# A change to a kernel

A Trainium2 kernel in raw Bass. Each change is traced through the code before it is run; then its result is given, and at the end why.

## The inputs

From the reference program:

~~~python
D_MODEL = 1024
BATCH = 1
SEQ = 512
DEPTH = 2
N_MIXERS = 2
N_A = (DEPTH + N_MIXERS - 1) // N_MIXERS
N_B = DEPTH // N_MIXERS
RWKV_HEAD = 64
RWKV_HEADS = D_MODEL // RWKV_HEAD
D_DECAY_LORA = max(32, int(round(1.8 * D_MODEL ** 0.5 / 32)) * 32)
D_AAA_LORA = max(32, int(round(1.8 * D_MODEL ** 0.5 / 32)) * 32)
D_MV_LORA = max(32, int(round(1.3 * D_MODEL ** 0.5 / 32)) * 32)
D_GATE_LORA = max(32, int(round(0.6 * D_MODEL ** 0.8 / 32)) * 32)
GN_EPS = RWKV_HEAD * 1e-5
ATT_HEADS = 16
ATT_HEAD_DIM = D_MODEL // ATT_HEADS
KV_LATENT = 128
IDX_HEADS = 8
IDX_DIM = 64
TOPK_MAX = 256
TOPK_DIV = 4
Q_BLOCK = 128
DSA_PROJ = ATT_HEADS * ATT_HEAD_DIM + KV_LATENT + IDX_HEADS * IDX_DIM + IDX_DIM + IDX_HEADS
REL_BUCKETS = 32
REL_MAX_DIST = 128
FFN_HIDDEN = -(-8 * D_MODEL // (3 * 256)) * 256
DEEPNORM_ALPHA = (2 * DEPTH) ** 0.25
DEEPNORM_BETA = (8 * DEPTH) ** -0.25
LN_EPS = 1e-5
DEPTH_2 = 1
HEAD_DIM = 64
N_HEADS_NSA = 8
N_KV_NSA = 2
N_HEADS_FOX = 8
def setup_inputs(seed=0):
    out = dict(first_inputs(seed))
    for name, value in second_inputs(seed + 1).items():
        if name != "x":
            out[name + "_2"] = value
    return out
def setup_inputs(seed=0):
    import zlib
    import numpy as np
    out = dict(_drawn_inputs(seed))
    spreads = {}
    factors = {'rwkv_w1': 8.0,
     'rwkv_w2': 8.0,
     'rwkv_a1': 4.354,
     'rwkv_a2': 4.32,
     'rwkv_k_k': 8.0,
     'rwkv_k_a': 6.0,
     'rwkv_lnx_g': 8.0,
     'rwkv_lnx_b': 5.192,
     'dsa_kv_norm': 6.871,
     'q_norm_nsa_2': 4.349,
     'k_norm_cmp_2': 7.334,
     'k_norm_slc_2': 7.906,
     'k_norm_win_2': 7.759,
     'cmp_pos_k_2': 8.0,
     'cmp_pos_v_2': 5.118,
     'q_norm_fox_2': 3.458,
     'k_norm_fox_2': 3.029,
     'ffn2_norm_2': 4.147,
     'ple_gate_norm_2': 26.316,
     'ple_norm_2': 10.834}
    for name, (base, spread) in spreads.items():
        noise = np.random.default_rng([zlib.crc32(name.encode()), seed]).standard_normal(out[name].shape)
        drawn = base * np.exp(spread * noise) if base else spread * noise
        out[name] = jnp.asarray(drawn.astype(out[name].dtype))
    for name, factor in factors.items():
        out[name] = (out[name] * factor).astype(out[name].dtype)
    return out
~~~

## The kernel

This version passes the check below. Parts that the changes do not touch are left out, as marked.

~~~python
import math
from contextlib import ExitStack
import numpy as np
import concourse.bass as bass
from concourse import mybir
P = 128
T = 512
D = 1024
KT = D // P
HID = 2816
HT = HID // P
CH = 64
NCH = T // CH
HD = 64
QT = T // P
# ... lines 16 to 20 left out
NCMP = 31
CMP_L = 32
CMP_S = 16
# ... lines 24 to 28 left out
AX = mybir.AxisListType
def columns(*parts):
    at, out = 0, {}
    for name, width in parts:
        out[name] = (at, width)
        at += width
    out["all"] = (0, at)
# ... lines 36 to 47 stand in the diff
        self.index = {n: k + 1 for k, n in enumerate(self.names)}
        assert len(self.index) == len(self.names)
    def enter(self, eng):
        eng.sem_inc(self.sem, len(self.names))
    def step(self, name):
        assert self.names[self.next % len(self.names)] == name, (self.names[self.next % len(self.names)], name)
        self.next += 1
        return self.sem, 1
    def __call__(self, name, turn=0, before=0):
        return self.sem, turn * len(self.names) + (len(self.names) * (1 - before) + self.index[name])
# ... lines 58 to 60 left out
    def step(self):
        return self.sem, 1
    def unit(self, turn, s, u):
        return self.sem, turn * 4 + (2 * s + u + 1)
    def __call__(self, s, turn, before=0):
        return self.sem, turn * 4 + (2 * s + 2 - 4 * before)
def build(nc, d):
    ctx = ExitStack()
    with ctx:
        def sem(name):
            return ctx.enter_context(nc.semaphore(name))
        def keep(name, shape, scope=ctx, dtype=F32):
            return scope.enter_context(nc.sbuf_tensor(name, shape, dtype))
# ... lines 74 to 76 left out
        def reached(who, name, turn=0):
            return who(name, turn)
# ... lines 79 to 81 left out
        vec = keep("vectors", [P, VC["all"][1]])
# ... lines 83 to 85 left out
        ps = ctx.enter_context(nc.psum_tensor("psum", [P, 8, T], F32))
# ... lines 87 to 90 left out
        def vcol(name, k=0):
            a = VC[name][0] + k
            return vec[:, a:a + 1]
# ... lines 94 to 113 left out
        def wtile(s, k, rows=P, width=P, at=0):
            return slot[s][0:rows, at + k * width:at + (k + 1) * width]
        def row(name, k):
            return d[name][bass.ds(k, 1), :, :].rearrange("a p n -> (a p) n")
        def mm(out, lhsT, rhs, start=True, stop=True):
            return nc.tensor.matmul(out, lhsT, rhs, start=start, stop=stop)
# ... lines 120 to 141 left out
        def modulation():
# ... lines 143 to 145 left out
            ready = sem("modulation_ready")
# ... lines 147 to 155 left out
            def act(act):
                act_done.enter(act)
                act.dma_start(vec[:, :], d["vectors"][:, :]).then_inc(tables_in, 16)
# ... lines 159 to 161 left out
                nc.scalar.activation(cond, cond, ACT.Silu).then_inc(*act_done.step("cond"))
            def dve(dve):
# ... lines 164 to 171 left out
                nc.vector.tensor_tensor(mods[:, 0:ADA_FIRST], inner[:, :], vec[:, a:a + ADA_FIRST], ALU.add).then_inc(
# ... lines 173 to 178 left out
        def time_mix_inputs(scope, hin, mods_ready):
# ... lines 180 to 185 left out
            zeroed = sem("gate_rows_zeroed")
# ... lines 187 to 238 left out
        def recurrence(scope, h, xs, lora, mix_pe, mix_act, mix_dve):
# ... lines 240 to 246 left out
            pairs = {n: keep(n + "_pairs", [P, NCH, P], scope) for n in ("a", "b", "k", "r", "Nab", "Nak", "XT")}
# ... lines 248 to 263 left out
            MEAN, SUM, RSTD, STD = range(4)
            fl = {n: flat[n][:, :] for n in flat}
# ... lines 266 to 269 left out
            PE = (["v tok", "Nab", "Nrb", "Nak", "Nrk", "X0"]
# ... lines 271 to 275 left out
            AC = ["v tok", "g", "X0", "Y1", "a tok", "Y2", "Nak v", "Y3", "Y4", "Y5", "F0", "F1", "y sq", "y std", "y gn"]
            DV = (["pv", "bonus", "Nab", "Nrb", "Nak", "Nrk"]
# ... lines 278 to 285 left out
            zeroed = sem("pairs_zeroed")
# ... lines 287 to 303 left out
            def rows(t, hh):
# ... lines 305 to 476 left out
            def dve(dve):
# ... lines 478 to 483 left out
                tt, ts, stt = nc.vector.tensor_tensor, nc.vector.tensor_scalar, nc.vector.scalar_tensor_tensor
# ... lines 485 to 501 left out
                    nc.vector.tensor_copy(pv[:, 0:LG], vec[:, bass.ds(p * 7 + VC["pair"][0], LG)]).then_inc(*in_dve.step("pv"))
# ... lines 503 to 511 left out
                    nc.vector.tensor_tensor_scan(fl["cum"], cmask("reset"), fl["sig"], 0.0, ALU.mult, ALU.add).then_inc(*in_dve.step("cum"))
# ... lines 513 to 542 left out
                    nc.vector.tensor_copy(pv[:, LG:LB + 1], vec[:, bass.ds(i * 7 + (VC["pair"][0] + LG), 2)]).then_inc(*dve_done.step("pv"))
# ... lines 544 to 792 left out
        def project(name, stream, sources, ready, factor, x_ready=()):
# ... lines 794 to 840 left out
        def layer_norm(name, scope, layer, half_layer, ready, following):
            parts = following and isinstance(following[3], tuple)
            full = keep(f"{name}_in", [P, 2, T], scope) if parts else None
            mean, std, rstd = (keep(f"{name}_{n}", [P, T], scope) for n in ("mean", "std", "rstd"))
            sq = keep(f"{name}_sq", [P, 2, T], scope)
            col = (layer * 2 + half_layer) * KT
            pe_done = steps(f"{name}_pe", ["sum"] + [f"sq{j}" for j in range(KT)])
            act_done = steps(f"{name}_act", ["mean"] + [f"sq{j}" for j in range(KT)] + ["std"]
                          + [f"{n}{j}" for j in range(KT) for n in (["shift", "in", "hi"] if parts else ["shift", "in"] if following else ["shift"])])
            dve_done = steps(f"{name}_dve", [f"centred{j}" for j in range(KT)] + ["rstd"] + [f"scaled{j}" for j in range(KT)]
                             + [f"lo{j}" for j in range(KT) if parts])
# ... lines 852 to 861 left out
            def act(act):
# ... lines 863 to 872 left out
                for j in range(KT):
                    act.wait_ge(*dve_done(f"scaled{j}"))
                    nc.scalar.activation(x[:, j, :], x[:, j, :], ACT.Identity, bias=vcol("ln_b", col + j)).then_inc(*act_done.step(f"shift{j}"))
                    if following:
# ... lines 877 to 880 left out
                        nc.scalar.activation(full[:, j % 2, :] if parts else to[:, j, :], x[:, j, :], ACT.Identity,
                                             bias=mod(l, sh, j), scale=mod(l, sc, j)).then_inc(*act_done.step(f"in{j}"))
# ... lines 883 to 913 left out
        def rms_norm(name, scope, source, ready, gains, out):
# ... lines 915 to 917 left out
            std, rstd = (keep(f"{name}_{m}", [P, T], scope) for m in ("std", "rstd"))
            sq = keep(f"{name}_sq", [P, 2, T], scope)
            pe_done = steps(f"{name}_pe", [f"sq{j}" for j in range(n)])
            act_done = steps(f"{name}_act", [f"sq{j}" for j in range(n)] + ["std"] + [f"hi{j}" for j in range(n) if parts])
            dve_done = steps(f"{name}_dve", ["rstd"] + [m for j in range(n + 1) for m in
                                                        [f"out{j}"] * (j < n) + [f"lo{j - 1}"] * (parts and j >= 1)])
# ... lines 924 to 971 left out
        def gated(name, split, scope, source, hid, ready):
# ... lines 973 to 1003 left out
            def act(act):
                act_done.enter(act)
                def hidden(i, s):
# ... lines 1007 to 1133 left out
        def feed_forward(name, scope, source, ready, factor, x_ready=()):
            split = Split(f"{name}_weights", scope)
            hid = parts_of(f"{name}_hidden", scope, HT)
# ... lines 1137 to 1139 left out
        def attend(name, scope, turns, work, out, ready, before, zero_first=()):
# ... lines 1141 to 1146 left out
            MAX, SUM, INV = range(3)
# ... lines 1148 to 1194 left out
            def act(act):
                S["act"].enter(act)
                with act.Fori(0, turns) as i:
                    before["act"][1](act, i, S)
                    for what, n in a_order:
                        w = work[n]["w"]
                        if what == "exp":
                            act.wait_ge(*S["dve"](f"neg{n}", i))
                            act.wait_ge(*earlier("T", n, 3, i))
                            ins = nc.scalar.activation(probs[:, n % 3, 0:w], sx[:, n % 3, 0:w], ACT.Exp,
                                                       bias=stat[:, MAX, n % 4:n % 4 + 1], accum_out=stat[:, SUM, n % 4:n % 4 + 1])
# ... lines 1206 to 1243 left out
        def sparse_attention(scope, h, branch, out):
            cb = keep("const_attention_1", [P, CB["all"][1]], scope)
            def cc(name):
                return const(name, cb, CB)
# ... lines 1248 to 1257 left out
            small_in, zeroed, rows_out = sem("rel_bias_in"), sem("index_queries_zeroed"), sem("bias_rows_out")
# ... lines 1259 to 1329 left out
            def act(act):
# ... lines 1331 to 1336 left out
                def index_queries(m):
# ... lines 1338 to 1341 left out
                    for hh, ab in ((0, "a"), (1, "b")):
                        r = slice(hh * HD, (hh + 1) * HD)
                        nc.scalar.activation(qi[r, m % 2, hh, :], ps[r, 4 + m % 2, :], ACT.Copy).then_inc(*act_done.step(f"qi{m}{ab}"))
                index_queries(0)
                act.wait_ge(*pe_done("ckv sq"))
                nc.scalar.activation(tmp[:, 1, :], ps[:, 3, :], ACT.Sqrt, bias=const("rms_eps"), scale=1.0 / P).then_inc(*act_done.step("ckv std"))
                act.wait_ge(*pe_done("bias"))
                nc.scalar.activation(brow[:, T:BIAS_LEN], ps[0:16, 1, 0:P], ACT.Copy)
                nc.scalar.activation(brow[:, 0:T], ps[0:16, 0, :], ACT.Copy).then_inc(*act_done.step("bias"))
                for t, (m, hh, q) in enumerate(todo):
                    w = (q + 1) * P
                    act.wait_ge(*pe_done(f"score{t}"))
                    if t >= 2:
                        act.wait_ge(*dve_done(f"add{t - 2}"))
# ... lines 1356 to 1358 left out
            def dve(dve):
# ... lines 1360 to 1363 left out
                nc.vector.tensor_scalar(wts[:, :, :], ps[:, 2, 0:QT * IH].rearrange("p (q h) -> p q h", h=IH),
                                                   IH ** -0.5 * HD ** -0.5, None, ALU.mult).then_inc(*dve_done.step("widx"))
                dve.wait_ge(*act_done("ckv std"))
                nc.vector.reciprocal(tmp[:, 1, :], tmp[:, 1, :]).then_inc(*dve_done.step("ckv rstd"))
                dve.wait_ge(*dve_done("ckv rstd"))
                nc.vector.scalar_tensor_tensor(ckv[:, :], ps[:, 0, :], vcol("kv_norm"), tmp[:, 1, :], ALU.mult, ALU.mult).then_inc(*dve_done.step("ckv"))
                for t, (m, hh, q) in enumerate(todo):
# ... lines 1371 to 1375 left out
                    else:
                        dve.wait_ge(*dve_done(f"add{t - QT + 1}"))
                        ins = nc.vector.scalar_tensor_tensor(score[:, q, 0:w], rel[:, t % 2, 0:w], weight, score[:, q, 0:w],
                                                             ALU.mult, ALU.add)
                    ins.then_inc(*dve_done.step(f"add{t}"))
                dve.wait_ge(att_in, 16)
                dve.wait_ge(*dve_done(f"add{NI - 1}"))
                for q in range(1, QT):
                    own = score[:, q, q * P:(q + 1) * P]
                    nc.vector.tensor_tensor(own, own, cc("causal")[:, T - P:T], ALU.add).then_inc(*dve_done.step(f"causal{q}"))
                dve.wait_ge(*dve_done(f"causal{QT - 1}"))
# ... lines 1387 to 1396 left out
                dve.wait_ge(*topk_done(f"take{QT - 1}", TOPK // 8 - 1))
# ... lines 1398 to 1403 left out
            vals = keep("dsa_values", [P, QT, P], scope)
# ... lines 1405 to 1417 left out
            def before_pe(pe, i, S):
# ... lines 1419 to 1428 left out
                mm(ps[:, 6, :], wtile(0, KT), qs[:, :]).then_inc(*S["pe"].step("lat0"))
                pe.wait_ge(*S["dve"]("v", i))
                mm(ps[:, 7, :], wtile(0, KT + 1), qs[:, :]).then_inc(*S["pe"].step("lat1"))
                pe.wait_ge(*S["act"]("lat1", i))
                pe.wait_ge(hank_in, i * 16 + 16)
            def before_act(act, i, S):
                act.wait_ge(*S["pe"]("q", i))
                nc.scalar.activation(qs[:, :], ps[:, 6, :], ACT.Copy, scale=HD ** -0.5).then_inc(*S["act"].step("q"))
                for hh in range(2):
                    act.wait_ge(*S["pe"](f"lat{hh}", i))
                    nc.scalar.activation(qz[:, hh, :], ps[:, 6 + hh, :], ACT.Copy).then_inc(*S["act"].step(f"lat{hh}"))
            def before_dve(dve, i, S):
                dve.wait_ge(*S["pe"]("v", i))
                nc.vector.tensor_copy(vals[:, :, :], ps[:, 7, :].rearrange("p (b n) -> p b n", n=P)).then_inc(*S["dve"].step("v"))
# ... lines 1443 to 1457 left out
            return [(S["act"], "out", N - 1)]
        def mixer_inputs(scope, h, branch):
            t = {}
            def have(name, shape):
                t[name] = keep(name, shape, scope)
                return t[name]
# ... lines 1464 to 1470 stand in the diff
            kcmp, vcmp = have("keys_cmp", [P, P]), have("values_cmp", [P, P])
            with ExitStack() as own:
                raw = keep("keys_raw", [P, 3, T], own)
                sq = keep("keys_sq", [P, 2, T], own)
                rstd = keep("keys_rstd", [P, 2, T], own)
                cos = keep("keys_cos", [P, T], own)
                sin = keep("keys_sin", [P, 3, T], own)
# ... lines 1478 to 1497 stand in the diff
                    sp.wait_ge(*l.vacated())
                    sp.dma_start(l.slot(row(f"mix_{n}", 0)), row(f"mix_{n}", 0)).then_inc(*l.arrival)
                sp.wait_ge(*reached(*branch[0]))
                sp.dma_start(cb[:, :], d["const_attention"][:, :]).then_inc(const_in, 16)
                sp.dma_start(w2[:, :], d["cmp_w2"][:, :]).then_inc(w2_in, 16)
                for n, l in enumerate(cmp_loads):
                    sp.wait_ge(*l.vacated())
                    sp.dma_start(l.slot(row("cmp_w1", n)), row("cmp_w1", n)).then_inc(*l.arrival)
                sp.wait_ge(*dve_done("-cum"))
# ... lines 1507 to 1514 stand in the diff
            def pe(pe):
                pe_done.enter(pe)
                pe.wait_ge(*load_a.arrived())
                for n, (name, bank) in enumerate((("kc", 0), ("vc", 1), ("slc", 2))):
                    for k in range(KT):
                        if n == 0:
                            pe.wait_ge(*reached(*branch[k]))
                        last = mm(ps[:, bank, :], wtile(0, n * KT + k), h[:, k, :], k == 0, k == KT - 1)
                    last.then_inc(*pe_done.step(name))
                at = 3 * KT * P
                for q in range(QT):
                    for k in range(KT):
                        last = mm(ps[:, 3, q * 24:(q + 1) * 24], h[:, k, q * P:(q + 1) * P], wtile(0, k, P, 24, at), k == 0, k == KT - 1)
                last.then_inc(*pe_done.step("gates"))
                for k in range(KT):
                    last = mm(ps[0:8, 4, :], wtile(0, k, P, 8, at + 24 * KT), h[:, k, :], k == 0, k == KT - 1)
                last.then_inc(*pe_done.step("fl"))
                pe.wait_ge(*load_b.arrived())
                for k in range(KT):
                    last = mm(ps[:, 5, :], wtile(1, k), h[:, k, :], k == 0, k == KT - 1)
                last.then_inc(*pe_done.step("win"))
                for q in range(QT):
                    for k in range(KT):
                        last = mm(ps[:, 6 + q // 2, (q % 2) * 256:(q % 2) * 256 + 256], h[:, k, q * P:(q + 1) * P],
# ... lines 1539 to 1568 stand in the diff
                for g in range(2):
                    for m in range(2):
                        last = mm(ps[g * HD:(g + 1) * HD, 0, 0:NCMP], w2[:, m * HD:(m + 1) * HD],
                                  hidden[:, 0, m, g * NCMP:(g + 1) * NCMP], m == 0, m == 1)
                last.then_inc(*pe_done.step("k2"))
# ... lines 1574 to 1580 stand in the diff
                mm(ps[:, 1, 0:NCMP], blockones, csq[:, 0, :]).then_inc(*pe_done.step("k2 sum"))
            def act(act):
                act_done.enter(act)
                a = nc.scalar.activation
# ... lines 1585 to 1594 stand in the diff
                a(sq[:, 1, :], ps[:, 5, :], ACT.Square).then_inc(*act_done.step("win sq"))
                for n, (name, bank) in enumerate((("slc", 3), ("win", 4))):
                    act.wait_ge(*pe_done(f"{name} sum"))
                    a(rstd[:, n, :], ps[:, bank, :], ACT.Sqrt, bias=const("rms_eps"), scale=1.0 / HD).then_inc(*act_done.step(f"{name} std"))
                act.wait_ge(*dve_done("z"))
                a(z[:, 1, :], z[:, 0, :], ACT.Abs).then_inc(*act_done.step("abs"))
                act.wait_ge(*act_done("abs"))
                a(z[:, 2, :], z[:, 1, :], ACT.Exp, scale=-1.0).then_inc(*act_done.step("exp"))
# ... lines 1603 to 1615 stand in the diff
                dve_done.enter(dve)
                tt, ts, stt = nc.vector.tensor_tensor, nc.vector.tensor_scalar, nc.vector.scalar_tensor_tensor
                dve.wait_ge(*pe_done("fl"))
                ts(z[:, 0, :], ps[0:8, 4, :], vcol("b_forget")[0:8, :], None, ALU.add).then_inc(*dve_done.step("z"))
# ... lines 1620 to 1640 stand in the diff
                    dve.wait_ge(*pe_done(f"{name} rot"))
                    tt(sin[:, n, :], ps[:, bank, :], cc("sin"), ALU.mult).then_inc(*dve_done.step(f"{name} sin"))
                    dve.wait_ge(*dve_done(f"{name} sin"))
                    tt(keys[name][:, :], keys[name][:, :], sin[:, n, :], ALU.add).then_inc(*dve_done.step(f"{name} add"))
                dve.wait_ge(*act_done("exp"))
                ts(z[:, 2, :], z[:, 2, :], 1.0, None, ALU.add).then_inc(*dve_done.step("1+e"))
                ts(z[:, 1, :], z[:, 0, :], 0.0, None, ALU.min).then_inc(*dve_done.step("min"))
                dve.wait_ge(*dve_done("min"))
# ... lines 1649 to 1660 stand in the diff
                stt(kcmp[:, 0:NCMP], ps[:, 0, 0:NCMP], vcol("k_cmp"), csq[:, 2, :], ALU.mult, ALU.mult).then_inc(*dve_done.step("k2"))
            phase(sp=sp, pool=pool, pe=pe, act=act, dve=dve)
            return t, cc, [(dve_done, "k2"), (act_done, "v2")], sums_out
        def grouped_attention(scope, h, t, cc, ready, out):
            qz = keep("nsa_queries", [P, 2, T], scope)
            sq, std, qn, qc, qsin = (keep(f"nsa_q_{n}", [P, T], scope) for n in ("sq", "std", "n", "cos", "sin"))
            gst = keep("pair_gates", [P, QT, 6], scope)
            zeroed = sem("nsa_queries_zeroed")
            N = 4
            work = []
            for hh in range(2):
                for q in range(QT):
# ... lines 1673 to 1681 left out
            def before_pe(pe, i, S):
# ... lines 1683 to 1688 left out
                pe.wait_ge(*S["dve"]("q sin", i, 1))
                mm(ps[:, 7, :], blockones, sq[:, :]).then_inc(*S["pe"].step("q sum"))
                pe.wait_ge(*S["dve"]("qn", i))
                mm(ps[:, 7, :], cc("rot"), qn[:, :]).then_inc(*S["pe"].step("q rot"))
                pe.wait_ge(*S["act"]("q1", i))
            def before_act(act, i, S):
                act.wait_ge(*S["pe"]("q", i))
                nc.scalar.activation(sq[:, :], ps[:, 6, :], ACT.Square).then_inc(*S["act"].step("q sq"))
                act.wait_ge(*S["pe"]("q sum", i))
                nc.scalar.activation(std[:, :], ps[:, 7, :], ACT.Sqrt, bias=const("rms_eps"), scale=1.0 / HD).then_inc(*S["act"].step("q std"))
                act.wait_ge(*S["dve"]("q add", i))
                act.wait_ge(zeroed, 1)
                for hh in range(2):
                    r = slice(hh * HD, (hh + 1) * HD)
                    nc.scalar.activation(qz[r, hh, :], qc[r, :], ACT.Copy, scale=HD ** -0.5).then_inc(*S["act"].step(f"q{hh}"))
            def before_dve(dve, i, S):
                dve.wait_ge(*S["dve"](f"diag{W - 1}", i, 1))
                alone(dve)
                nc.vector.tensor_copy(gst[:, :, :], t["gates"][:, :, bass.ds(i * 6, 6)]).then_inc(*S["dve"].step("gates"))
                dve.wait_ge(*S["dve"]("gates", i))
# ... lines 1709 to 1712 left out
                dve.wait_ge(*S["act"]("q std", i))
                nc.vector.reciprocal(std[:, :], std[:, :]).then_inc(*S["dve"].step("q rstd"))
                dve.wait_ge(*S["dve"]("q rstd", i))
                nc.vector.scalar_tensor_tensor(qn[:, :], ps[:, 6, :], vcol("q_nsa"), std[:, :], ALU.mult, ALU.mult).then_inc(*S["dve"].step("qn"))
                dve.wait_ge(*S["dve"]("qn", i))
                nc.vector.tensor_tensor(qc[:, :], qn[:, :], cc("cos"), ALU.mult).then_inc(*S["dve"].step("q cos"))
                dve.wait_ge(*S["pe"]("q rot", i))
                nc.vector.tensor_tensor(qsin[:, :], ps[:, 7, :], cc("sin"), ALU.mult).then_inc(*S["dve"].step("q sin"))
                dve.wait_ge(*S["dve"]("q sin", i))
                nc.vector.tensor_tensor(qc[:, :], qc[:, :], qsin[:, :], ALU.add).then_inc(*S["dve"].step("q add"))
            def pool(pool):
                for r in ready:
                    pool.wait_ge(*reached(*r))
                nc.gpsimd.memset(qz[:, :, :], 0.0).then_inc(zeroed, 1)
# ... lines 1727 to 1737 left out
        def forgetting_attention(scope, h, cc, ready, sums_out, out):
            qz = keep("fox_queries", [P, 2, T], scope)
            kn = keep("fox_keys", [P, T], scope)
            vals = keep("fox_values", [P, QT, P], scope)
            sq, std = (keep(f"fox_{n}", [P, T], scope) for n in ("sq", "std"))
            left, right = (keep(f"forget_{n}", [P, 2, T], scope) for n in ("left", "right"))
            zeroed, sums_in = sem("fox_zeroed"), sem("forget_sums_in")
            N = 4
            work = []
            for hh in range(2):
                for q in range(QT):
                    w = (q + 1) * P
                    tok = slice(q * P, (q + 1) * P)
# ... lines 1751 to 1754 left out
            def before_pe(pe, i, S):
                pe.wait_ge(*load.arrived(i))
                for n, name in enumerate("qk"):
# ... lines 1758 to 1764 left out
                    else:
                        pe.wait_ge(*S["act"]("q std", i))
                    mm(ps[:, 7, :], blockones, sq[:, :]).then_inc(*S["pe"].step(f"{name} sum"))
                pe.wait_ge(*S["act"]("k std", i))
# ... lines 1769 to 1775 left out
            def before_act(act, i, S):
                for name in "qk":
                    act.wait_ge(*S["pe"](name, i))
                    if name == "k":
                        act.wait_ge(*S["pe"]("q sum", i))
                    nc.scalar.activation(sq[:, :], ps[:, 6, :], ACT.Square).then_inc(*S["act"].step(f"{name} sq"))
                    act.wait_ge(*S["pe"](f"{name} sum", i))
# ... lines 1783 to 1827 left out
        def gated_embedding(scope, h, branch):
# ... lines 1829 to 1888 left out
            def add(dve):
# ... lines 1890 to 1899 left out
        ready = modulation()
# ... lines 1901 to 1933 left out
        with ExitStack() as scope:
            normed, _ = layer_norm("ln11", scope, 1, 1, summed, None)
# ... lines 1936 to 1941 left out
        with ExitStack() as outer:
# ... lines 1943 to 1945 left out
            with ExitStack() as scope:
                mixed = keep("mixed", [P, KT, T], scope)
                t, cc, ready, sums_out = mixer_inputs(scope, h, branch)
# ... lines 1949 to 1971 left out
        def _(eng):
# ... lines 1973 to 1975 left out
        def _(eng):
# ... lines 1977 to 1979 left out
        def _(eng):
# ... lines 1981 to 1983 left out
        def _(eng):
# ... lines 1985 to 1987 left out
        def _(eng):
            for program in programs["pool"]:
                program(eng)
def constant_tables():
# ... lines 1992 to 1995 left out
    cb = np.zeros((P, CB["all"][1]), np.float32)
    def put(table, where, name, values):
        a, n = where[name]
        table[:np.shape(values)[0], a:a + n] = np.reshape(values, (np.shape(values)[0], n))
# ... lines 2000 to 2008 left out
    put(cr, CR, "reset", np.tile(np.arange(T) % CH != 0, (P, 1)))
    put(cb, CB, "flip", s + t == P - 1)
    u = np.arange(T)[None, :]
    put(cb, CB, "causal", np.where(u - (T - P) > s, NEG, 0.0))
    half = HD // 8
    inv = np.float32(500000.0) ** (-np.arange(0, 2 * half, 2, dtype=np.float32) / np.float32(2 * half))
    angle = np.arange(T, dtype=np.float32)[None, :] * inv[:, None]
    cos, sin, rot = np.ones((HD, T)), np.zeros((HD, T)), np.zeros((P, P))
    for part in range(2):
        cos[part * half:(part + 1) * half] = np.cos(angle)
        sin[part * half:(part + 1) * half] = np.sin(angle)
    put(cb, CB, "cos", np.tile(cos, (2, 1)))
    put(cb, CB, "sin", np.tile(sin, (2, 1)))
    for g in range(2):
        for e in range(half):
# ... lines 2024 to 2029 stand in the diff
    put(cb, CB, "cmp_valid", token[:, :, 0] >= CMP_L - 1)
    n = np.maximum(T - 1 - np.arange(BIAS_LEN), 0)
    large = 16 + (np.log(np.maximum(n, 1).astype(np.float32) / np.float32(16)) / np.float32(math.log(128 / 16))
                  * np.float32(16)).astype(np.int32)
    bucket = np.where(n < 16, n, np.minimum(large, 31))
    put(cb, CB, "onehot", bucket[None, :] == np.arange(32)[:, None])
    return ca, cr, cb
def kernel(**inputs):
# ... lines 2038 to 2043 left out
    def rows(w):
        return w.reshape(-1, P, w.shape[1]).transpose(1, 0, 2).reshape(P, -1)
    def col(v):
        return v.reshape(-1, P).T
    def pad(w, n):
        return np.concatenate([w, np.zeros((n - w.shape[0],) + w.shape[1:], np.float32)], 0)
    def feature_major(v):
        return np.ascontiguousarray(v.reshape(T, -1, P).transpose(2, 1, 0))
    ca, cr, cb = constant_tables()
    d = {"const_all": ca, "const_recurrence": cr, "const_attention": cb, "x": feature_major(a["x"][0])}
    pair = np.stack([col(a[n].reshape(-1)) for n in ("rwkv_w0", "rwkv_a0", "rwkv_k_k", "rwkv_k_a", "rwkv_r_k", "rwkv_lnx_g",
                                                     "rwkv_lnx_b")], 2).reshape(P, -1)
# ... lines 2056 to 2067 stand in the diff
    d["lora1"] = rows(np.concatenate([a["rwkv_w1"][0], a["rwkv_a1"][0], a["rwkv_g1"][0]], 1))[None]
    second = [tiles(pad(w, P)) for w in (a["rwkv_w2"][0], a["rwkv_a2"][0], a["rwkv_g2"][0][:P], a["rwkv_g2"][0][P:])]
    d["rwkv"] = np.concatenate([tiles(a["rwkv_w_rkv"][0, m]) for m in range(3)] + second, 2)
    d["rwkv_out"] = tiles(a["rwkv_w_out"][0])
    def feed_forward(name, gate, up, down):
        d[f"{name}_in"] = np.concatenate([tiles(gate), tiles(up)], 2)
        d[f"{name}_out"] = tiles(down)
# ... lines 2075 to 2082 left out
    d["dsa_index"] = tiles(wqi).reshape(2, 2, P, D).transpose(0, 2, 1, 3).reshape(2, P, 2 * D)
    uk, uv = a["dsa_w_uk"][0], a["dsa_w_uv"][0]
    none = np.zeros((8, HD, P), np.float32)
    d["dsa_heads"] = np.concatenate([tiles(wq), np.concatenate([uk[0::2], none], 1), np.concatenate([none, uk[1::2]], 1),
                                     np.concatenate([uv[0::2], uv[1::2]], 2)], 2)
    d["dsa_out"] = tiles(a["dsa_w_out"][0])
    d["rel_bias"] = a["rel_bias"]
    sizes = (512, P, P, P, P, P, P, 24, 512, 512, 512, 8)
    qa, kc, vc, ks, vs, kw, vw, ga, qf, kf, vf, fl = np.split(a["w_in_2"][0], np.cumsum(sizes)[:-1], 1)
    ga = ga.reshape(D, 2, 4, 3).transpose(0, 2, 1, 3).reshape(D, 24)
    d["mix_0"] = np.concatenate([tiles(kc)[0], tiles(vc)[0], tiles(ks)[0], rows(ga), rows(fl)], 1)[None]
    d["mix_1"] = np.concatenate([tiles(kw)[0], rows(np.concatenate([vs, vw], 1))], 1)[None]
# ... lines 2095 to 2102 stand in the diff
    d["mix_out"] = tiles(np.concatenate([w[:512][order], w[512:]]))
    d["ple"] = np.concatenate([tiles(a["ple_w_gate_2"][0]), tiles(a["ple_w_proj_2"][0])], 2)
    d["embedding"] = feature_major(a["p_2"][0, 0])
    d = {k: np.ascontiguousarray(v) for k, v in d.items()}
    nc = bacc.Bacc("TRN2", target_bir_lowering=False, num_devices=1)
    d = {"in_" + k: v for k, v in d.items()}
# ... lines 2109 to 2116 left out
~~~

## The check

Each version is built for the chip and then run in the instruction-level simulator with its race detector on. The run must end, and the outputs must be finite and agree with the reference within bounds. A version can fail by a data race, a semaphore race, a deadlock, NaN or inf, wrong values, a read of memory that it has not written, or a refusal by the build. The simulator fills memory that was never written with NaN and refuses most reads of bytes that still belong to an earlier tile.

## Change 1, to the kernel above

~~~diff
--- before.py
+++ after.py
@@ -36,12 +36,12 @@
     return out
 CA = columns(("ident", P), ("blockones", P), ("ones", P), ("ln_eps", 1), ("gn_eps", 1), ("rms_eps", 1))
 CR = columns(("strict", P), ("incl", P), *[(f"level{k}", P) for k in range(6)], ("reset", T))
-CB = columns(("flip", P), ("causal", T), ("cos", T), ("sin", T), ("rot", P), ("cmp_mask", QT * P),
+CB = columns(("flip", P), ("causal", T), ("cos", T), ("sin", T), ("rot", P), ("twice0", P), ("twice1", P), ("cmp_mask", QT * P),
              ("cmp_valid", QT), ("onehot", BIAS_LEN))
 VC = columns(("ada_b", 96), ("ln_g", 32), ("ln_b", 32), ("mu", 48), ("pair", 56), ("ffn1", KT),
              ("mix", KT), ("ffn2", KT), ("ple_gate", KT), ("ple", KT), ("out_norm", KT), ("kv_norm", 1),
              ("q_nsa", 1), ("k_cmp", 1), ("k_slc", 1), ("k_win", 1), ("q_fox", 1), ("k_fox", 1),
-             ("b_forget", 1), ("pos_k", CMP_L), ("pos_v", CMP_L))
+             ("b_forget", 1), ("pos_k", CMP_L // 2), ("pos_v", CMP_L // 2))
 class Steps:
     def __init__(self, sem, names):
         self.sem, self.names, self.next = sem, list(names), 0
@@ -1464,7 +1464,6 @@
             cb = have("const_attention_2", [P, CB["all"][1]])
             def cc(name):
                 return const(name, cb, CB)
-            kz = {n: have(f"tokens_{n}", [P, 2, T]) for n in "kv"}
             keys = {n: have(f"keys_{n}", [P, T]) for n in ("slc", "win")}
             vals = have("values", [P, QT, 2 * P])
             gates = have("gates", [P, QT, 24])
@@ -1478,20 +1477,22 @@
                 z = keep("forget", [8, 5, T], own)
                 c2 = keep("forget_sums", [8, 2, T], own)
                 hidden = keep("cmp_hidden", [P, 2, 2, 2 * NCMP], own)
-                posb = keep("cmp_pos", [P, 4], own)
+                toks = keep("cmp_tokens", [P, 2, T], own)
+                blocks = keep("cmp_blocks", [P, 2, CMP_L // 2, 2 * NCMP], own)
                 w2 = keep("cmp_w2", [P, 4 * HD], own)
                 csq = keep("cmp_sq", [P, 3, NCMP], own)
             zeroed, const_in, w2_in, sums_out = sem("mixer_zeroed"), sem("mixer_constants_in"), sem("cmp_w2_in"), sem("forget_sums_out")
-            loads_n = 8
-            PE = (["kc", "vc", "slc", "gates", "fl", "win", "vals", "slc sum", "win sum", "kc rot", "slc rot", "win rot"]
-                  + [f"cmp{n}" for n in range(loads_n)] + ["k2", "v2", "k2 sum"])
-            AC = ["slc sq", "kc", "v0", "v1", "gates", "win sq", "slc std", "win std", "abs", "exp", "ln",
+            loads_n = 4
+            PE = (["kc", "vc", "slc", "gates", "fl", "win", "vals", "kc rot", "slc sum", "win sum", "v twice", "k twice", "slc rot",
+                   "win rot"] + [f"cmp{n}" for n in range(loads_n)] + ["k2", "v2", "k2 sum"])
+            AC = ["slc sq", "kc", "vc", "gates", "win sq", "slc std", "win std", "abs", "exp", "ln",
                   "hid k0", "hid k1", "hid v0", "hid v1", "k2 sq", "v2", "k2 std"]
-            DV = (["z", "vals0", "vals1"] + [f"{n} {m}" for n in ("slc", "win") for m in ("rstd", "n")]
-                  + ["kc cos", "kc sin", "kc0", "kc1"] + [f"{n} {m}" for n in ("slc", "win") for m in ("cos", "sin", "add")]
-                  + ["1+e", "min", "logf", "cum", "-cum", "pos k", "pos v", "k2 rstd", "k2"])
+            DV = (["z", "vals0", "vals1", "kc cos", "kc sin", "kc"] + [f"{n} {m}" for n in ("slc", "win") for m in ("rstd", "n")]
+                  + [f"blocks {u}{g}{r}{n}" for u in "vk" for g in range(2) for r in range(2) for n in range(2)] + [f"{n} {m}" for n in ("slc", "win") for m in ("cos", "sin", "add")]
+                  + ["1+e", "min", "logf", "cum", "-cum", "k2 rstd", "k2"])
             pe_done, act_done, dve_done = (steps(f"in2_{n}", q) for n, q in (("pe", PE), ("act", AC), ("dve", DV)))
             load_a, load_b = Loads(0, 1, pe_done, "fl"), Loads(1, 1, pe_done, "vals")
+            CMP_BANKS = ((3, 4), (2, 5))
             cmp_loads = [Loads(n % 2, 1, pe_done, f"cmp{n}") for n in range(loads_n)]
             def sp(sp):
                 for n, l in enumerate((load_a, load_b)):
@@ -1507,8 +1508,6 @@
                 sp.dma_start(d["forget_scratch"].rearrange("s h t -> h s t"), c2[:, :, :]).then_inc(sums_out, 16)
             def pool(pool):
                 pool.wait_ge(*reached(*branch[0]))
-                for n in (kz["k"], kz["v"]):
-                    nc.gpsimd.memset(n[:, :, :], 0.0).then_inc(zeroed, 1)
                 for n in (kcmp, vcmp):
                     nc.gpsimd.memset(n[:, :], 0.0).then_inc(zeroed, 1)
                 nc.gpsimd.memset(z[:, 4, :], 1.0).then_inc(zeroed, 1)
@@ -1539,30 +1538,33 @@
                                   wtile(1, k, P, 2 * P, KT * P), k == 0, k == KT - 1)
                 last.then_inc(*pe_done.step("vals"))
                 pe.wait_ge(const_in, 16)
+                pe.wait_ge(*act_done("kc"))
+                mm(ps[:, 0, :], cc("rot"), raw[:, 2, :]).then_inc(*pe_done.step("kc rot"))
                 for n, (name, bank, free) in enumerate((("slc", 3, (act_done, "gates")), ("win", 4, (dve_done, "z")))):
                     pe.wait_ge(*act_done(f"{name} sq"))
                     pe.wait_ge(*reached(*free))
                     mm(ps[:, bank, :], blockones, sq[:, n, :]).then_inc(*pe_done.step(f"{name} sum"))
-                pe.wait_ge(*act_done("kc"))
-                mm(ps[:, 0, :], cc("rot"), raw[:, 2, :]).then_inc(*pe_done.step("kc rot"))
+                for u, ready, banks in (("v", (act_done, "vc"), (6, 7)), ("k", (dve_done, "kc"), (0, 1))):
+                    pe.wait_ge(*reached(*ready))
+                    if u == "v":
+                        pe.wait_ge(*dve_done("vals1"))
+                    for g in range(2):
+                        last = mm(ps[:, banks[g], :], cc(f"twice{g}"), toks[:, "kv".index(u), :])
+                    last.then_inc(*pe_done.step(f"{u} twice"))
                 for n, (name, bank) in enumerate((("slc", 2), ("win", 5))):
                     pe.wait_ge(*dve_done(f"{name} n"))
                     mm(ps[:, bank, :], cc("rot"), raw[:, n, :]).then_inc(*pe_done.step(f"{name} rot"))
-                pe.wait_ge(*dve_done("kc1"))
-                pe.wait_ge(*act_done("v1"))
-                pe.wait_ge(*dve_done("win sin"))
-                pe.wait_ge(*dve_done("vals1"))
+                pe.wait_ge(*act_done("win std"))
                 for n, l in enumerate(cmp_loads):
+                    u, part = n // 2, n % 2
+                    pe.wait_ge(*dve_done(f"blocks {'kv'[u]}111"))
+                    pe.wait_ge(*dve_done("win sin"))
                     pe.wait_ge(*l.arrived())
-                    u, part = n // 4, n % 4
                     for e in range(CMP_L // 4):
-                        tok = part * (CMP_L // 4) + e
-                        first, final = tok == 0, tok == CMP_L - 1
+                        pair = part * (CMP_L // 4) + e
                         for m in range(2):
-                            w = wtile(n % 2, e * 2 + m)
-                            toks = kz["kv"[u]][:, :, tok:tok + CMP_S * (NCMP - 1) + 1:CMP_S]
-                            mm(ps[:, 2 * u + m, 0:2 * NCMP].rearrange("p (g n) -> p g n", g=2), w, toks, first, final)
-                            last = mm(ps[:, 4 + 2 * u + m, 0:1], w, vcol("pos_" + "kv"[u], tok), first, final)
+                            last = mm(ps[:, CMP_BANKS[u][m], 0:2 * NCMP], wtile(n % 2, e * 2 + m), blocks[:, u, pair, :],
+                                      pair == 0, pair == CMP_L // 2 - 1)
                     last.then_inc(*pe_done.step(f"cmp{n}"))
                 pe.wait_ge(w2_in, 16)
                 pe.wait_ge(*act_done("hid k1"))
@@ -1574,7 +1576,7 @@
                 pe.wait_ge(*act_done("hid v1"))
                 for g in range(2):
                     for m in range(2):
-                        last = mm(ps[0:NCMP, 2, g * HD:(g + 1) * HD], hidden[:, 1, m, g * NCMP:(g + 1) * NCMP],
+                        last = mm(ps[0:NCMP, 6, g * HD:(g + 1) * HD], hidden[:, 1, m, g * NCMP:(g + 1) * NCMP],
                                   w2[:, (2 + m) * HD:(3 + m) * HD], m == 0, m == 1)
                 last.then_inc(*pe_done.step("v2"))
                 pe.wait_ge(*act_done("k2 sq"))
@@ -1585,10 +1587,7 @@
                 act.wait_ge(*pe_done("slc"))
                 a(sq[:, 0, :], ps[:, 2, :], ACT.Square).then_inc(*act_done.step("slc sq"))
                 a(raw[:, 2, :], ps[:, 0, :], ACT.Copy).then_inc(*act_done.step("kc"))
-                act.wait_ge(zeroed, 5)
-                for g in range(2):
-                    r = slice(g * HD, (g + 1) * HD)
-                    a(kz["v"][r, g, :], ps[r, 1, :], ACT.Copy).then_inc(*act_done.step(f"v{g}"))
+                a(toks[:, 1, :], ps[:, 1, :], ACT.Copy).then_inc(*act_done.step("vc"))
                 act.wait_ge(*pe_done("gates"))
                 a(gates[:, :, :], ps[:, 3, 0:QT * 24].rearrange("p (q n) -> p q n", n=24), ACT.Sigmoid).then_inc(*act_done.step("gates"))
                 act.wait_ge(*pe_done("win"))
@@ -1603,13 +1602,14 @@
                 act.wait_ge(*dve_done("1+e"))
                 a(z[:, 3, :], z[:, 2, :], ACT.Ln).then_inc(*act_done.step("ln"))
                 for u in range(2):
-                    act.wait_ge(*dve_done("pos " + "kv"[u]))
+                    act.wait_ge(*pe_done(f"cmp{2 * u + 1}"))
                     for m in range(2):
-                        a(hidden[:, u, m, :], ps[:, 2 * u + m, 0:2 * NCMP], ACT.Silu, bias=posb[:, 2 * u + m:2 * u + m + 1]).then_inc(*act_done.step(f"hid {'kv'[u]}{m}"))
+                        a(hidden[:, u, m, :], ps[:, CMP_BANKS[u][m], 0:2 * NCMP], ACT.Silu).then_inc(*act_done.step(f"hid {'kv'[u]}{m}"))
                 act.wait_ge(*pe_done("k2"))
                 a(csq[:, 0, :], ps[:, 0, 0:NCMP], ACT.Square).then_inc(*act_done.step("k2 sq"))
                 act.wait_ge(*pe_done("v2"))
-                a(vcmp[0:NCMP, :], ps[0:NCMP, 2, 0:P], ACT.Copy).then_inc(*act_done.step("v2"))
+                act.wait_ge(zeroed, 3)
+                a(vcmp[0:NCMP, :], ps[0:NCMP, 6, 0:P], ACT.Copy).then_inc(*act_done.step("v2"))
                 act.wait_ge(*pe_done("k2 sum"))
                 a(csq[:, 1, :], ps[:, 1, 0:NCMP], ACT.Sqrt, bias=const("rms_eps"), scale=1.0 / HD).then_inc(*act_done.step("k2 std"))
             def dve(dve):
@@ -1620,21 +1620,30 @@
                 dve.wait_ge(*pe_done("vals"))
                 for b in range(2):
                     nc.vector.tensor_copy(vals[:, 2 * b:2 * b + 2, :], ps[:, 6 + b, :].rearrange("p (q n) -> p q n", q=2)).then_inc(*dve_done.step(f"vals{b}"))
+                dve.wait_ge(const_in, 16)
+                dve.wait_ge(*act_done("kc"))
+                tt(cos[:, :], raw[:, 2, :], cc("cos"), ALU.mult).then_inc(*dve_done.step("kc cos"))
+                dve.wait_ge(*pe_done("kc rot"))
+                tt(sin[:, 2, :], ps[:, 0, :], cc("sin"), ALU.mult).then_inc(*dve_done.step("kc sin"))
+                dve.wait_ge(*dve_done("kc sin"))
+                tt(toks[:, 0, :], cos[:, :], sin[:, 2, :], ALU.add).then_inc(*dve_done.step("kc"))
                 for n, (name, bank) in enumerate((("slc", 2), ("win", 5))):
                     dve.wait_ge(*act_done(f"{name} std"))
                     nc.vector.reciprocal(rstd[:, n, :], rstd[:, n, :]).then_inc(*dve_done.step(f"{name} rstd"))
                     dve.wait_ge(*dve_done(f"{name} rstd"))
                     stt(raw[:, n, :], ps[:, bank, :], vcol(f"k_{name}"), rstd[:, n, :], ALU.mult, ALU.mult).then_inc(*dve_done.step(f"{name} n"))
-                dve.wait_ge(const_in, 16)
-                dve.wait_ge(*act_done("kc"))
-                tt(cos[:, :], raw[:, 2, :], cc("cos"), ALU.mult).then_inc(*dve_done.step("kc cos"))
-                dve.wait_ge(*pe_done("kc rot"))
-                tt(sin[:, 2, :], ps[:, 0, :], cc("sin"), ALU.mult).then_inc(*dve_done.step("kc sin"))
-                dve.wait_ge(zeroed, 5)
-                dve.wait_ge(*dve_done("kc sin"))
-                for g in range(2):
-                    r = slice(g * HD, (g + 1) * HD)
-                    tt(kz["k"][r, g, :], cos[r, :], sin[r, 2, :], ALU.add).then_inc(*dve_done.step(f"kc{g}"))
+                for u, banks in (("v", (6, 7)), ("k", (0, 1))):
+                    dve.wait_ge(*pe_done(f"{u} twice"))
+                    for g in range(2):
+                        for r in range(2):
+                            for later in range(2):
+                                rows, pairs = slice(r * HD, (r + 1) * HD), slice(8 * later, 8 * later + 8)
+                                tokens = ps[rows, banks[g], CMP_S * later:CMP_S * (later + NCMP)].rearrange(
+                                    "p (n e r) -> p e n r", e=8, r=2)[:, :, :, r]
+                                a, _ = VC[f"pos_{u}"]
+                                position = vec[rows, a + 8 * later:a + 8 * later + 8].unsqueeze(2).to_broadcast([HD, 8, NCMP])
+                                tt(blocks[rows, "kv".index(u), pairs, g * NCMP:(g + 1) * NCMP], tokens, position,
+                                   ALU.add).then_inc(*dve_done.step(f"blocks {u}{g}{r}{later}"))
                 for n, (name, bank) in enumerate((("slc", 2), ("win", 5))):
                     dve.wait_ge(*dve_done(f"{name} n"))
                     tt(keys[name][:, :], raw[:, n, :], cc("cos"), ALU.mult).then_inc(*dve_done.step(f"{name} cos"))
@@ -1649,12 +1658,10 @@
                 dve.wait_ge(*act_done("ln"))
                 tt(z[:, 0, :], z[:, 1, :], z[:, 3, :], ALU.subtract).then_inc(*dve_done.step("logf"))
                 dve.wait_ge(*dve_done("logf"))
+                dve.wait_ge(zeroed, 3)
                 nc.vector.tensor_tensor_scan(c2[:, 0, :], z[:, 4, :], z[:, 0, :], 0.0, ALU.mult, ALU.add).then_inc(*dve_done.step("cum"))
                 dve.wait_ge(*dve_done("cum"))
                 ts(c2[:, 1, :], c2[:, 0, :], -1.0, None, ALU.mult).then_inc(*dve_done.step("-cum"))
-                for u in range(2):
-                    dve.wait_ge(*pe_done(f"cmp{4 * u + 3}"))
-                    nc.vector.tensor_copy(posb[:, 2 * u:2 * u + 2], ps[:, 4 + 2 * u:6 + 2 * u, 0]).then_inc(*dve_done.step("pos " + "kv"[u]))
                 dve.wait_ge(*act_done("k2 std"))
                 nc.vector.reciprocal(csq[:, 2, :], csq[:, 1, :]).then_inc(*dve_done.step("k2 rstd"))
                 dve.wait_ge(*dve_done("k2 rstd"))
@@ -2024,6 +2031,8 @@
             rot[g * HD + e + half, g * HD + e] = -1.0
             rot[g * HD + e, g * HD + e + half] = 1.0
     put(cb, CB, "rot", rot)
+    for g in range(2):
+        put(cb, CB, f"twice{g}", s == g * HD + t % HD)
     token = np.arange(P)[:, None, None] + P * np.arange(QT)[None, :, None]
     ends = np.arange(P)[None, None, :] * CMP_S + CMP_L - 1
     put(cb, CB, "cmp_mask", np.where((ends <= token) & (np.arange(P) < NCMP), 0.0, NEG))
@@ -2056,12 +2065,14 @@
     order = np.concatenate([np.arange(g * 256 + j * HD, g * 256 + j * HD + HD) for j in range(4) for g in range(2)])
     def twice(v):
         return np.concatenate([v.reshape(-1)] * 2)[:, None]
+    def two_by_two(v):
+        return v.reshape(-1, P).T
     vectors = [col(a["ada_b"]), col(a["ln_g"]), col(a["ln_b"]), col(a["rwkv_mu"]), pair, col(a["ffn1_norm_2"]),
                col(a["mix_norm_2"]), col(a["ffn2_norm_2"]), col(a["ple_gate_norm_2"]), col(a["ple_norm_2"]),
                col(np.concatenate([a["out_norm_nsa_2"][0][order], a["out_norm_fox_2"][0]])), col(a["dsa_kv_norm"]),
                twice(a["q_norm_nsa_2"]), twice(a["k_norm_cmp_2"]), twice(a["k_norm_slc_2"]), twice(a["k_norm_win_2"]),
                twice(a["q_norm_fox_2"]), twice(a["k_norm_fox_2"]), pad(a["b_forget_2"].reshape(-1, 1), P),
-               pad(a["cmp_pos_k_2"][0].T, P), pad(a["cmp_pos_v_2"][0].T, P)]
+               two_by_two(a["cmp_pos_k_2"][0]), two_by_two(a["cmp_pos_v_2"][0])]
     d["vectors"] = np.concatenate(vectors, 1)
     d["ada"] = np.concatenate([a["ada_w"][i].T.reshape(6 * KT, P, D) for i in range(2)])
     d["c_rows"] = np.broadcast_to(a["c"].reshape(1, D), (P, D))
@@ -2095,8 +2106,7 @@
     d["nsa_q"] = tiles(qa[:, order])
     d["fox_qkv"] = np.concatenate([tiles(qf), tiles(kf), tiles(vf)], 2)
     def first_map(w):
-        w = w.reshape(4, 8, HD, 256).transpose(0, 2, 1, 3).reshape(4, HD, 8 * 256)
-        return np.concatenate([w, w], 1)
+        return w.reshape(2, 8, P, 256).transpose(0, 2, 1, 3).reshape(2, P, 8 * 256)
     d["cmp_w1"] = np.concatenate([first_map(a["cmp_k_w1_2"][0]), first_map(a["cmp_v_w1_2"][0])])
     d["cmp_w2"] = np.concatenate([rows(a["cmp_k_w2_2"][0]), rows(a["cmp_v_w2_2"][0])], 1)
     w = a["w_out_2"][0]
~~~

### Trace

1. Hunks in order.
   - `CB` gains `twice0` and `twice1` (128 columns each). `pos_k` and `pos_v` shrink from 32 to 16 columns.
   - `kz` and `posb` go. `toks` [P,2,512] and `blocks` [P,2,16,62] come. `loads_n` drops from 8 to 4, the three step lists change, and `CMP_BANKS = ((3,4),(2,5))` is new.
   - Pool keeps three memsets.
   - PE moves `kc rot` up, adds `v twice` (banks 6,7) and `k twice` (banks 0,1), and rebuilds the cmp loop. `v2` moves to bank 6.
   - ACT writes `toks[:,1]`, applies Silu without a bias, and has a moved `zeroed` wait.
   - DVE moves the kc work up, adds 16 block adds, moves a `zeroed` wait, and loses the `pos` copies.
   - Host: the twice tables, `two_by_two`, and `first_map`.

2. Do the step lists match the issue order?
   - PE code: kc, vc, slc, gates, fl, win, vals, kc rot, slc sum, win sum, v twice, k twice, slc rot, win rot, cmp0..3, k2, v2, k2 sum. That is the list.
   - ACT code: slc sq, kc, vc, gates, win sq, both std, abs, exp, ln, hid k0 to v1, k2 sq, v2, k2 std. Equal.
   - DVE code: z, vals0, vals1, kc cos, kc sin, kc, slc rstd/n, win rstd/n, then blocks v000..v111 and k000..k111, slc and win cos/sin/add, 1+e, min, logf, cum, -cum, k2 rstd, k2. Equal, so the assertion in `step` holds.

3. Can the moved work form a cycle?
   - DVE `kc sin` needs PE `kc rot`, which needs ACT `kc` and `const_in`. Neither needs later DVE work.
   - `slc rstd` needs ACT `slc std`, then PE `slc sum`, then ACT `gates`. `win sum` needs DVE `z`, which is early.
   - `v twice` needs ACT `vc` and DVE `vals1`. `k twice` needs DVE `kc`. `slc rot` needs `slc n`, which DVE issues before its wait for `v twice`.
   - DVE then needs `k twice`, then `slc rot` and `win rot`; PE reaches both before its wait for `win sin`.
   - ACT `ln` needs `1+e`, after `win add`. PE cmp0 needs only `win std`, `blocks k111`, `win sin` and its load. No cycle appears.

4. PSUM banks, one by one.
   - Bank 0: kc is read by ACT before `kc rot`. `kc sin` reads that before `kc`, which `k twice` waits for. The k blocks read it, and `k2` comes after `blocks k111`.
   - Bank 1: `vc` is copied out by ACT. The v turn's wait on `vc` precedes `k twice` on PE. `k2 sum` comes after the k blocks.
   - Bank 2: `slc sq` and `slc n` finish before `slc rot`. `slc sin` finishes before `win sin`, which precedes cmp2.
   - Bank 5: `win sq` was waited for before `win sum`, and `win n` precedes `win rot`. `win sin` guards cmp2.
   - Banks 3 and 4: ACT `win std` covers `slc std` as well, and `pe.wait_ge(*act_done("win std"))` stands before cmp0.
   - Banks 6 and 7: `vals1` guards `v twice`. `v2` in bank 6 comes long after the waits for `blocks k111`, and those blocks follow the v blocks on DVE.
   - While ACT reads 3 and 4 for `hid k`, PE writes 2 and 5. `k2` to bank 0 waits for `hid k1`. No shared bank is left unordered.

5. Accumulation. For cmp0, pair runs 0..7 with start at pair 0; for cmp1 it runs 8..15 with stop at 15. The two m chains open together but in different banks, so a start cannot clear the other's written bits, the per-bank hazard the Trainium skill's PSUM page describes. `v2` opens group g=1 in bank 6 only after g=0 has finished; g=0 data stays, since a start clears bits and not data.

6. Does `twice` duplicate the right features? lhsT[s,t] is 1 where s = 64g + t%64, so out[t] = toks[64g + t%64]. `causal` fixes s as the partition column; t's definition is left out, but `flip` needs it to be the other axis. Both 64-row halves of bank `banks[g]` hold group g.

7. Block slices.
   - With later=0, tokens 0:496; with later=1, 16:512. Both have 496 = 31·8·2 elements, inside the bank.
   - After the rearrange and index r, element (e,n) is token 16n + 16·later + 2e + r. The pair is 8·later + e, so the window token is 2·pair + r.
   - First: later 0, e 0, n 0, r 0 gives token 0. Last: later 1, e 7, n 30, r 1 gives 480+16+14+1 = 511.
   - Does reusing r for half and parity break anything? Rows r·64.. must hold parity r, which the weights in step 8 want.

8. Host layouts.
   - `first_map` views 2048 rows as (2,8,128): row = 128·pair + 64·r + f = 64·(2·pair + r) + f. Free column is e·256 + m·128 + j, which is `wtile(n % 2, e * 2 + m)`.
   - `cmp_w1` then has 2+2 rows for loads 0..3, with u = n//2: k, k, v, v. `"kv".index("v")` is 1, matching ACT's `toks[:, 1, :]`.
   - `two_by_two` reshapes [32,64] to [16,128] and transposes, so partition 64r+f, column pair holds pos[2·pair+r, f]. Width 16 equals the new `VC` entries.
   - Adding the position before the linear map equals the former bias after it. Both g receive it.

9. Operand legality of the block adds. Output is SBUF fp32 with 64 partitions, 8 (step 62) by 31. One input is PSUM with steps 2 and 16. The other is SBUF with steps 1 and 0. Only one tensor is in PSUM, and all three start at the same partition 0 or 64. Three dims each, from dim 0 partitions. `blocks` is filled wholly: 2 halves × 2 sets of 8 pairs × 2×31 columns. PE operands are plain fp32 tiles in SBUF, and the `blocks` operand of the cmp matmuls is 62 columns wide.

10. Removed waits on `zeroed`. Pool now increments three times: kcmp, vcmp, z[4]. ACT waits for 3 before writing `vcmp`. DVE waits for 3 before the scan that reads z[4], and its later `kcmp` write follows that wait. The table `cb` is covered by `const_in` on both PE and DVE; `vec` was loaded at the start.

11. Same-engine reads on DVE: `kc` waits for `kc sin`, which also covers `kc cos`. Block adds depend on PE results and `vec` only. In `dve`, the new locals `a`, `rows` and `pairs` have no earlier use there; in `pe`, `toks` is no longer assigned and resolves to the tensor.

12. Space and reuse. `toks` adds 4096 B and `blocks` 7936 B; `kz` frees 8192, `cb` adds 1024, `posb` frees 16 and `vec` 128. Net is +4720 B in this phase and +896 B in sparse attention. The complete total cannot be formed; the printed tensors of this phase come to about 110 KiB beside x and slots, far from 208 KiB.
    The later attention reuses the `own` bytes behind `dve k2` and `act v2`. `dve k2` follows `k2 std` and PE's last matmul, so reads of toks, blocks, hidden and w2 are over. `c2` keeps its offset from the start of `own`, so its overlap with later tensors does not change. The earlier tenants of the shifted bytes are in left-out lines; toks and blocks are first written after PE has waited for all eight `branch` steps.

13. Loads: cmp2 and cmp3 reuse slots 0 and 1 after `cmp0` and `cmp1`, through `vacated`. Four rows are fetched and four consumed; the class body is left out, but its arguments keep their form.

14. Weighing: no fault has been found in order, banks, values or operands. The riskiest new access is the cmp matmuls in banks 2 to 5, closed by the waits on `win std` and `win sin`; next are the strided PSUM block reads, closed by `dve.wait_ge(*pe_done(f"{u} twice"))`. Remaining doubt is in the broadcast operand's acceptance by the builder and in moved SBUF addresses. The forecast is that the version should pass.

Verdict before the run: it passes the check (chance of passing: 88 in 100).

### Result

The version passed the check.

## Why change 1 passed

A near version failed with a data race:

~~~text
RaceCondition: Single-core race (core 0)
READ(forget) without proper synchronization with prior op WRITE(forget) which is Pool instruction #175, but this READ is only synchronized with Pool instructions through #172.
Prior Instruction I-9464 :  PL Memset out=[dt.float32@forget_set+2048:[[2560, 8], [1, 512]]] mode=Const constant=1065353216  update:S[mixer_zeroed]++1
[cut]
~~~

From that version to this one:

~~~diff
--- before.py
+++ after.py
@@ -1659,4 +1659,5 @@
                 tt(z[:, 0, :], z[:, 1, :], z[:, 3, :], ALU.subtract).then_inc(*dve_done.step("logf"))
                 dve.wait_ge(*dve_done("logf"))
+                dve.wait_ge(zeroed, 3)
                 nc.vector.tensor_tensor_scan(c2[:, 0, :], z[:, 4, :], z[:, 0, :], 0.0, ALU.mult, ALU.add).then_inc(*dve_done.step("cum"))
                 dve.wait_ge(*dve_done("cum"))
~~~

The easiest thing to lose was the ordering of Pool's `nc.gpsimd.memset(z[:, 4, :], 1.0)` before the scan that reads `z[:, 4, :]`. Before the change, DVE had `dve.wait_ge(zeroed, 5)` ahead of the kc adds. That wait served the `kz` fills, and it also covered the later scan. With `kz` gone, the wait went too. The added `dve.wait_ge(zeroed, 3)` directly before `tensor_tensor_scan` restores the order: Pool increments `zeroed` for `kcmp`, `vcmp` and `z`, so only all three increments make 3.

The near version differs by exactly this line. Its message names a READ of `forget` against the Pool memset at `forget_set+2048`. `z` is [8, 5, 512], so plane 4 starts at element 2048. The row step 2560 and constant 1065353216, the bits of 1.0, fit as well. The reader is likely the scan, since the message does not print it. The waits before the scan, such as `logf` and `ln`, pass through PE, ACT and DVE and never follow `zeroed`.

The `kcmp` write was less exposed: ACT waits for `zeroed` before `v2`, and DVE waits for the later `k2 std`. The rule that a cross-engine read needs a semaphore between it and its producer stands in the Trainium skill's architecture overview, and the message enforces it.

On a chip. No chip run of this version is shown, and a pass in the simulator leaves that open.

The trace in hindsight. The forecast was right. Step 10 decided the point that the near version exposes: it counts three Pool increments and places the wait for 3 before the scan that reads `z[4]`. Step 14 ranks the cmp matmuls and the PSUM block reads as riskiest and does not name this wait, although step 10 had closed it.

The net of 4720 B, the 496 tokens, the last token 511 and the 62 columns all recount.

The result settles the open doubts for this check: the broadcast operand was accepted and the moved SBUF addresses caused no reported fault. Step 6 rested on the left-out definitions of `s` and `t`, step 12 on left-out allocations, and step 13 on the left-out `Loads` body.

To carry over. When a change removes buffers together with the semaphore wait that guarded them, list every other fill counted by that semaphore, and check that each later reader on that engine still has a wait with the new count.
